# Re-laid split-weight ring buffers with two alignments per slot, and the SBUF rearranged to pay for it

A Trainium2 kernel in raw Bass, reviewed for correctness before it was run.

## The reference

~~~python
import jax, jax.numpy as jnp
from jax import lax
import numpy as np
D_MODEL = 2048
BATCH = 1
SEQ = 256
DEPTH = 2
HEAD_DIM = 64
ATTN_WIDTH = D_MODEL // 2
N_Q_HEADS = ATTN_WIDTH // HEAD_DIM
N_KV_HEADS = N_Q_HEADS // 4
Q_PER_KV = N_Q_HEADS // N_KV_HEADS
KV_WIDTH = N_KV_HEADS * HEAD_DIM
WINDOW = 128
ATTN_BLOCK = 128
SSM_WIDTH = D_MODEL - ATTN_WIDTH
SSM_HEAD_DIM = 64
SSM_HEADS = SSM_WIDTH // SSM_HEAD_DIM
SSM_GROUPS = 4
HEADS_PER_GROUP = SSM_HEADS // SSM_GROUPS
D_STATE = 128
CONV_WIDTH = 4
CHUNK = 128
CONV_CH = SSM_WIDTH + 2 * SSM_GROUPS * D_STATE
MIX_WIDTH = ATTN_WIDTH + SSM_WIDTH
SPLIT_SIZES = (ATTN_WIDTH, KV_WIDTH, KV_WIDTH, SSM_WIDTH, CONV_CH, SSM_HEADS)
IN_PROJ_WIDTH = sum(SPLIT_SIZES)
SPLIT_POINTS = tuple(int(s) for s in np.cumsum(SPLIT_SIZES)[:-1])
D_FF = ((8 * D_MODEL // 3 + 255) // 256) * 256
EPS = 1e-6
DT_MIN = 0.001
DT_MAX = 0.1
kernel_name = 'hybrid_swa_sink_mamba2_parallel_heads'
def rms_norm(x, w):
    xf = x.astype(jnp.float32)
    y = xf * lax.rsqrt(jnp.mean(xf * xf, axis=-1, keepdims=True) + EPS)
    return (y * w.astype(jnp.float32)).astype(x.dtype)
def alibi_slopes():
    h = np.arange(1, N_Q_HEADS + 1, dtype=np.float32)
    return jnp.asarray(np.power(np.float32(2.0), -8.0 * h / N_Q_HEADS), jnp.float32)
def sliding_window_attention(q, k, v, q_norm_w, k_norm_w, sinks):
    b, L = q.shape[0], q.shape[1]
    nb = L // ATTN_BLOCK
    q = rms_norm(q, q_norm_w)
    k = rms_norm(k, k_norm_w)
    qb = q.reshape(b, nb, ATTN_BLOCK, N_KV_HEADS, Q_PER_KV, HEAD_DIM)
    def band(t):
        tb = t.reshape(b, nb, ATTN_BLOCK, N_KV_HEADS, HEAD_DIM)
        prev = jnp.pad(tb, ((0, 0), (1, 0), (0, 0), (0, 0), (0, 0)))[:, :-1]
        return jnp.concatenate([prev, tb], axis=2)
    kb, vb = band(k), band(v)
    scores = jnp.einsum('bnqhgd,bnkhd->bnhgqk', qb, kb,
                        preferred_element_type=jnp.float32) * (HEAD_DIM ** -0.5)
    r = jnp.arange(ATTN_BLOCK)[:, None]
    j = jnp.arange(2 * ATTN_BLOCK)[None, :]
    dist = ATTN_BLOCK + r - j
    key_pos = (jnp.arange(nb)[:, None, None] - 1) * ATTN_BLOCK + j[None]
    valid = (dist >= 0)[None] & (dist < WINDOW)[None] & (key_pos >= 0)
    slopes = alibi_slopes().reshape(N_KV_HEADS, Q_PER_KV)
    bias = -slopes[:, :, None, None] * dist.astype(jnp.float32)
    scores = jnp.where(valid[None, :, None, None], scores + bias, -jnp.inf)
    sink = sinks.astype(jnp.float32).reshape(N_KV_HEADS, Q_PER_KV)[None, None, :, :, None, None]
    m = jnp.maximum(jnp.max(scores, axis=-1, keepdims=True), sink)
    p = jnp.exp(scores - m)
    probs = p / (jnp.sum(p, axis=-1, keepdims=True) + jnp.exp(sink - m))
    out = jnp.einsum('bnhgqk,bnkhd->bnqhgd', probs.astype(vb.dtype), vb)
    return out.reshape(b, L, ATTN_WIDTH)
def causal_depthwise_conv(u, w, bias):
    out = lax.conv_general_dilated(u, w[:, None, :], window_strides=(1,),
                                   padding=[(CONV_WIDTH - 1, 0)],
                                   dimension_numbers=('NWC', 'WIO', 'NWC'),
                                   feature_group_count=u.shape[-1])
    return out + bias
def ssd_chunked(xs, dt, a, bm, cm):
    b, L = xs.shape[0], xs.shape[1]
    nc = L // CHUNK
    x = xs.reshape(b, nc, CHUNK, SSM_GROUPS, HEADS_PER_GROUP, SSM_HEAD_DIM)
    dtc = dt.reshape(b, nc, CHUNK, SSM_GROUPS, HEADS_PER_GROUP)
    bc = bm.reshape(b, nc, CHUNK, SSM_GROUPS, D_STATE)
    cc = cm.reshape(b, nc, CHUNK, SSM_GROUPS, D_STATE)
    cum = jnp.cumsum(dtc * a.reshape(SSM_GROUPS, HEADS_PER_GROUP), axis=2)
    xdt = x * dtc[..., None]
    cum_t = jnp.moveaxis(cum, 2, -1)
    seg = cum_t[..., :, None] - cum_t[..., None, :]
    causal = jnp.tril(jnp.ones((CHUNK, CHUNK), dtype=bool))
    decay = jnp.exp(jnp.where(causal, seg, -jnp.inf))
    cb = jnp.einsum('bclgn,bcsgn->bcgls', cc, bc)
    y_diag = jnp.einsum('bcgkls,bcsgkp->bclgkp', cb[:, :, :, None] * decay, xdt)
    decay_to_end = jnp.exp(cum[:, :, -1:] - cum)
    states = jnp.einsum('bclgn,bclgk,bclgkp->bcgkpn', bc, decay_to_end, xdt)
    chunk_decay = jnp.exp(cum[:, :, -1])
    def step(h, inp):
        s_c, d_c = inp
        return h * d_c[..., None, None] + s_c, h
    init = jnp.zeros((b, SSM_GROUPS, HEADS_PER_GROUP, SSM_HEAD_DIM, D_STATE), states.dtype)
    _, prev = lax.scan(step, init, (jnp.moveaxis(states, 1, 0), jnp.moveaxis(chunk_decay, 1, 0)))
    prev = jnp.moveaxis(prev, 0, 1)
    y_off = jnp.einsum('bclgn,bcgkpn,bclgk->bclgkp', cc, prev, jnp.exp(cum))
    return (y_diag + y_off).reshape(b, L, SSM_HEADS, SSM_HEAD_DIM)
def mamba2_mixer(z, xbc, dt_raw, conv_w, conv_b, dt_bias, a_log, d_skip, norm_w):
    b, L = z.shape[0], z.shape[1]
    xbc = jax.nn.silu(causal_depthwise_conv(xbc, conv_w, conv_b)).astype(jnp.float32)
    xs = xbc[..., :SSM_WIDTH].reshape(b, L, SSM_HEADS, SSM_HEAD_DIM)
    bm = xbc[..., SSM_WIDTH:SSM_WIDTH + SSM_GROUPS * D_STATE].reshape(b, L, SSM_GROUPS, D_STATE)
    cm = xbc[..., SSM_WIDTH + SSM_GROUPS * D_STATE:].reshape(b, L, SSM_GROUPS, D_STATE)
    dt = jax.nn.softplus(dt_raw.astype(jnp.float32) + dt_bias.astype(jnp.float32))
    a = -jnp.exp(a_log.astype(jnp.float32))
    y = ssd_chunked(xs, dt, a, bm, cm) + d_skip.astype(jnp.float32)[:, None] * xs
    g = (y.reshape(b, L, SSM_WIDTH) * jax.nn.silu(z.astype(jnp.float32)))
    g = g.reshape(b, L, SSM_GROUPS, SSM_WIDTH // SSM_GROUPS)
    g = g * lax.rsqrt(jnp.mean(g * g, axis=-1, keepdims=True) + EPS)
    g = g.reshape(b, L, SSM_WIDTH) * norm_w.astype(jnp.float32)
    return g.astype(z.dtype)
def setup_inputs(seed: int = 0) -> dict:
    key = jax.random.key(seed)
    ks = jax.random.split(key, 20)
    f32 = jnp.float32
    def nrm(k, shape, scale):
        return jax.random.normal(k, shape, f32) * scale
    log_dt = jax.random.uniform(ks[9], (DEPTH, SSM_HEADS), f32,
                                float(np.log(DT_MIN)), float(np.log(DT_MAX)))
    dt0 = jnp.exp(log_dt)
    dt_bias = dt0 + jnp.log(-jnp.expm1(-dt0))
    return {
        'x': nrm(ks[0], (BATCH, SEQ, D_MODEL), 1.0),
        'attn_norm_w': 1.0 + nrm(ks[1], (DEPTH, D_MODEL), 0.02),
        'w_in': nrm(ks[2], (DEPTH, D_MODEL, IN_PROJ_WIDTH), D_MODEL ** -0.5),
        'q_norm_w': 1.0 + nrm(ks[3], (DEPTH, HEAD_DIM), 0.02),
        'k_norm_w': 1.0 + nrm(ks[4], (DEPTH, HEAD_DIM), 0.02),
        'sinks': nrm(ks[5], (DEPTH, N_Q_HEADS), 0.5),
        'conv_w': nrm(ks[6], (DEPTH, CONV_WIDTH, CONV_CH), CONV_WIDTH ** -0.5),
        'conv_b': nrm(ks[7], (DEPTH, CONV_CH), 0.02),
        'dt_bias': dt_bias,
        'a_log': jnp.log(jax.random.uniform(ks[8], (DEPTH, SSM_HEADS), f32, 1.0, 16.0)),
        'd_skip': 1.0 + nrm(ks[10], (DEPTH, SSM_HEADS), 0.1),
        'ssm_norm_w': 1.0 + nrm(ks[11], (DEPTH, SSM_WIDTH), 0.02),
        'w_out': nrm(ks[12], (DEPTH, MIX_WIDTH, D_MODEL), MIX_WIDTH ** -0.5),
        'ffn_norm_w': 1.0 + nrm(ks[13], (DEPTH, D_MODEL), 0.02),
        'w_gate': nrm(ks[14], (DEPTH, D_MODEL, D_FF), D_MODEL ** -0.5),
        'w_up': nrm(ks[15], (DEPTH, D_MODEL, D_FF), D_MODEL ** -0.5),
        'w_down': nrm(ks[16], (DEPTH, D_FF, D_MODEL), D_FF ** -0.5),
    }
def reference(x, attn_norm_w, w_in, q_norm_w, k_norm_w, sinks, conv_w, conv_b, dt_bias,
              a_log, d_skip, ssm_norm_w, w_out, ffn_norm_w, w_gate, w_up, w_down):
    b, L = x.shape[0], x.shape[1]
    for l in range(DEPTH):
        h = rms_norm(x, attn_norm_w[l])
        proj = h @ w_in[l]
        q, k, v, z, xbc, dt_raw = jnp.split(proj, SPLIT_POINTS, axis=-1)
        attn = sliding_window_attention(
            q.reshape(b, L, N_Q_HEADS, HEAD_DIM),
            k.reshape(b, L, N_KV_HEADS, HEAD_DIM),
            v.reshape(b, L, N_KV_HEADS, HEAD_DIM),
            q_norm_w[l], k_norm_w[l], sinks[l])
        ssm = mamba2_mixer(z, xbc, dt_raw, conv_w[l], conv_b[l], dt_bias[l], a_log[l],
                           d_skip[l], ssm_norm_w[l])
        mixed = jnp.concatenate([attn.astype(x.dtype), ssm.astype(x.dtype)], axis=-1) @ w_out[l]
        x = (x + mixed).astype(x.dtype)
        h = rms_norm(x, ffn_norm_w[l])
        ff = (jax.nn.silu(h @ w_gate[l]) * (h @ w_up[l])) @ w_down[l]
        x = (x + ff).astype(x.dtype)
    return x
_drawn_inputs = setup_inputs
def setup_inputs(seed=0):
    import zlib
    import numpy as np
    out = dict(_drawn_inputs(seed))
    spreads = {}
    factors = {'q_norm_w': 8.0,
     'k_norm_w': 8.0,
     'sinks': 87.978,
     'ssm_norm_w': 3.326,
     'ffn_norm_w': 3.181}
    for name, (base, spread) in spreads.items():
        noise = np.random.default_rng([zlib.crc32(name.encode()), seed]).standard_normal(out[name].shape)
        drawn = base * np.exp(spread * noise) if base else spread * noise
        out[name] = __import__('jax').numpy.asarray(drawn.astype(out[name].dtype))
    for name, factor in factors.items():
        out[name] = (out[name] * factor).astype(out[name].dtype)
    return out
~~~

## The kernel before

This version failed with a data race:

~~~text
RaceCondition: Single-core race (core 0)
WRITE(w_hi_s_52) without proper synchronization with prior op READ(w_hi) which is DVE instruction #366, but this WRITE is only synchronized with DVE instructions through #361.
Prior Instruction I-20623 : DVE TensorTensor wait:S[hi_split]>=102 out=[dt.float32r@w_lo_set+1024:[[4096, 128], [1, 1024]]] in=[dt.float32@raw_set+1024:[[4096, 128], [1, 1024]], dt.float32@w_hi_set+1024:[[4096, 128], [1, 1024]]] op=AluOpType.subtract  update:S[lo_split]++1
Current Instruction I-17599 : ACT TensorCopy wait:S[pair_used]>=105 out=[dt.float32r@w_hi_s_52_set:[[4096, 128], [1, 1024]]] in=[dt.float32@raw_set:[[4096, 128], [1, 1024]]]  update:S[hi_split]++1
~~~

Parts that the change does not touch are left out, as marked.

~~~python
import math
from contextlib import ExitStack
import concourse.bass as bass
from concourse import mybir
ALU = mybir.AluOpType
ACT = mybir.ActivationFunctionType
F32 = mybir.dt.float32
F32R = mybir.dt.float32r
BF16 = mybir.dt.bfloat16
AX_X = mybir.AxisListType.X
P = 128
N = 512
HEAD = 64
Q_PER_KV = 4
CONV_W = 4
EPS = 1e-6
NEG = -1.0e30
RING = 4
WARM = 12
LEAD = 3
B_, C_ = 2, 3
def hybrid_decoder(nc, x, attn_norm_w, w_in, q_norm_w, k_norm_w, sinks, conv_w, conv_b, dt_bias, a_log,
                   d_skip, ssm_norm_w, w_out, ffn_norm_w, w_gate, w_up, w_down, out):
    DEPTH, D, _ = w_in.shape
    T = x.shape[1] // P
    TOK = T * P
    KT = D // P
    HQ = sinks.shape[1]
    HKV = HQ // Q_PER_KV
    HS = dt_bias.shape[1]
    GROUPS = 4
    HPG = HS // GROUPS
    GW = HPG * HEAD
    FF = w_gate.shape[2]
    FCH = FF // N
    DCH = D // N
    CT = N // P
    PPG = KT // 2
    assert T == 2 and KT == 16 and HQ == 16 and HS == 16 and FF == FCH * N and PPG % RING == 0
    KV_COL = HQ * HEAD
    Z_COL = KV_COL + 2 * HKV * HEAD
    XBC_COL = Z_COL + HS * HEAD
    DT_COL = XBC_COL + conv_b.shape[1]
    IN_COLS = [XBC_COL + N * j for j in range(4)] + [KV_COL, 0, N, Z_COL, Z_COL + N]
    G_IN = len(IN_COLS)
    OUT_ROWS = [0, 2, 4, 8, 10, 6, 12, 14]
    P_OUT = G_IN * PPG
    P_FF = P_OUT + DCH * PPG
    FT = FF // P
    PER_FF = 2 * PPG
    P_DOWN = P_FF + FCH * PER_FF
    DOWN = FT // 2
    PAIRS = P_DOWN + DCH * DOWN
    ALL = DEPTH * PAIRS
    GROUPS_ALL = G_IN + DCH + 2 * FCH + DCH
    def weights_stationary(p):
        return P_FF <= p < P_DOWN
    def bank_of(layer, idx):
        return 2 * ((layer * GROUPS_ALL + idx) % 2)
    def in_bank(layer, g):
        return bank_of(layer, g)
    def out_bank(layer, n):
        return bank_of(layer, G_IN + n)
    def gate_bank(layer, c):
        return bank_of(layer, G_IN + DCH + 2 * c)
    def up_bank(layer, c):
        return bank_of(layer, G_IN + DCH + 2 * c + 1)
    def down_bank(layer, n):
        return bank_of(layer, G_IN + DCH + 2 * FCH + n)
    V_ATTN, V_FFN, V_SSM, V_CB, V_CW = 0, KT, 2 * KT, 2 * KT + 8, 2 * KT + 8 + 16
    V_Q = V_CW + CONV_W * 16
    V_K = V_Q + 1
    VROWS = V_K + 1
    SLOPES = [float(2.0 ** (-8.0 * (h + 1) / HQ)) for h in range(HQ)]
    ctx = ExitStack()
    with ctx:
        def sb(name, shape, dt=F32, align=32):
            return ctx.enter_context(nc.sbuf_tensor(name, shape, dt, align_bytes=align))
        def sem(name):
            return ctx.enter_context(nc.semaphore(name))
        ps = ctx.enter_context(nc.psum_tensor("ps", [P, 8, N], F32))
        dta_ = nc.alloc_sbuf_tensor_at("dta", [P, T, HS], F32, offset=16512)
        dt = nc.alloc_sbuf_tensor_at("dt", [P, T, HS], F32, offset=16512 + 128)
        ncum = nc.alloc_sbuf_tensor_at("ncum", [P, T, HS], F32, offset=16512 + 256)
        raw = sb("raw", [P, RING, 2, N], F32, 512)
        w_hi = sb("w_hi", [P, RING, 2, N], F32R, 512)
        sb("w_gap", [P, 32])
        w_lo = sb("w_lo", [P, RING, 2, N], F32R, 128)
        sb("w_end", [P, 32])
        w_hi_s = nc.alloc_sbuf_tensor_at("w_hi_s", [P, RING, 2, N], F32R, offset=33280 + 64)
        w_lo_s = nc.alloc_sbuf_tensor_at("w_lo_s", [P, RING, 2, N], F32R, offset=33280 + RING * 2 * N * 4 + 128 + 64)
        def split_buffers(p):
            return (w_hi_s, w_lo_s) if weights_stationary(p) else (w_hi, w_lo)
        xr = sb("xr", [P, T, D], F32, 128)
        h_hi = sb("h_hi", [P, KT, TOK], F32R, 128)
        h_lo = sb("h_lo", [P, KT, TOK], F32R, 128)
        stage = sb("stage", [P, 2, T, N])
        ident = sb("ident", [P, P])
        identb = sb("identb", [P, P], BF16)
        tri = sb("tri", [P, P])
        ones = sb("ones", [P, P])
        maskb = sb("maskb", [P, HPG, P], BF16)
        dist = sb("dist", [P, 3 * P])
        MEANS = [D, HEAD, GW]
        numbers = sb("numbers", [P, 8])
        vrows = sb("vrows", [VROWS, P])
        vecs = sb("vecs", [P, VROWS])
        qw = sb("qw", [P, 1])
        dtb = sb("dtb", [P, HS])
        alog = sb("alog", [P, HS])
        dskip = sb("dskip", [P, HS])
        sink = sb("sink", [P, HQ])
        wdt = sb("wdt", [P, KT, HS])
        wdt_s = sb("wdt_s", [P, KT * 2 * HS + P - 2 * HS], F32R)
        wdt_parts = wdt_s[:, 0:KT * 2 * HS].rearrange("p (k a h) -> p k a h", a=2, h=HS)
        ssx = sb("ssx", [P, T, DCH])
        xsum = sb("xsum", [P, T])
        rsv = sb("rsv", [P, T])
        rs = sb("rs", [P, T])
        ssq = sb("ssq", [P, T, 8])
        rqv = sb("rqv", [P, T, 8])
        rq = sb("rq", [P, T, 8])
        ssg = sb("ssg", [P, 2, T, 2])
        rgv = sb("rgv", [P, T, 2])
        rg = sb("rg", [P, T, 2])
        rsb = sb("rsb", [P, TOK])
        ea = sb("ea", [P, HS])
        cums = sb("cums", [P, 3, HS])
        crest = sb("crest", [P, T, HS])
        PIECE = 32
        cpart = sb("cpart", [P, T, 4, PIECE], BF16)
        cumT = sb("cumT", [P, TOK], BF16)
        pick = sb("pick", [P, HS], BF16)
        togo = sb("togo", [P, HS])
        ecum = sb("ecum", [P, HS])
        dte = sb("dte", [P, HS])
        vaug = sb("vaug", [P, T, HKV, HEAD + 1])
        mx = sb("mx", [P, 4, 2, T])
        es = sb("es", [P, 2, 2, T])
        den = sb("den", [P, 2, 2, T])
        TILE = TOK * 4
        at_hi = (229344 - 2 * FT * TILE) // 1024 * 1024
        at_lo = at_hi + FT * TILE
        m_hi = f_hi = nc.alloc_sbuf_tensor_at("f_hi", [P, FT, TOK], F32R, offset=at_hi)
        m_lo = f_lo = nc.alloc_sbuf_tensor_at("f_lo", [P, FT, TOK], F32R, offset=at_lo)
        sp = nc.alloc_sbuf_tensor_at("sp", [P, 6, T, HS], F32, offset=at_lo + FT * TILE)
        dtx = nc.alloc_sbuf_tensor_at("dtx", [P, T, HS], F32, offset=at_lo + FT * TILE + 6 * T * HS * 4)
        free = {at_hi + KT * TILE: at_lo, at_lo + KT * TILE: at_lo + FT * TILE}
        def under(name, shape):
            size = 4 * math.prod(shape[1:])
            for at, end in free.items():
                if at + size <= end:
                    del free[at]
                    free[at + size] = end
                    return nc.alloc_sbuf_tensor_at(name, shape, F32, offset=at)
            raise ValueError(name)
        acc = under("acc", [P, CT, TOK])
        bt = under("bt", [P, GROUPS, TOK])
        ctm = under("ctm", [P, GROUPS, TOK])
        ys = under("ys", [P, T, HS * HEAD])
        kT = under("kT", [P, HKV, TOK])
        qT = under("qT", [P, HQ // 2, TOK])
        sc = under("sc", [P, 2, 2, 3 * P])
        decay = under("decay", [P, 2, HPG, P])
        pT = under("pT", [P, 2, 3 * P])
        btok = under("btok", [P, GROUPS, P])
        xdt = under("xdt", [P, 2, GW])
        dx = under("dx", [P, 2, GW])
        ao = under("ao", [P, 2, T, P])
        xde = under("xde", [P, GW])
        state = under("state", [P, GW])
        dtT = under("dtT", [P, TOK])
        raw_landed = [sem(f"raw_landed{i}") for i in range(RING)]
        hi_split = sem("hi_split")
        lo_split = sem("lo_split")
        pair_used = sem("pair_used")
        act_evac = sem("act_evac")
        mixed_added, down_added = sem("mixed_added"), sem("down_added")
        x_landed = [sem(f"x_landed{n}") for n in range(4)]
        rows_landed = sem("rows_landed")
        params_landed = sem("params_landed")
        set_up, ident_ready, const_ready = sem("set_up"), sem("ident_ready"), sem("const_ready")
        vec_psum, vec_ready = sem("vec_psum"), sem("vec_ready")
        xT_psum, h_hi_ready, h_lo_ready = sem("xT_psum"), sem("h_hi_ready"), sem("h_lo_ready")
        x_squares, x_sums, rs_ready = sem("x_squares"), sem("x_sums"), sem("rs_ready")
        wdt_hi_ready, wdt_lo_ready, dt_psum = sem("wdt_hi_ready"), sem("wdt_lo_ready"), sem("dt_psum")
        dtT_ready, dt_turned = sem("dtT_ready"), sem("dt_turned")
        cpart_ready, cumT_psum, cumT_ready = sem("cpart_ready"), sem("cumT_psum"), sem("cumT_ready")
        dt_abs, dt_exp, dta_ready = sem("dt_abs"), sem("dt_exp"), sem("dta_ready")
        cum_psum, cum_ready, ecum_ready = sem("cum_psum"), sem("cum_ready"), sem("ecum_ready")
        ch_psum, conv_ready, silu_ready = sem("ch_psum"), sem("conv_ready"), sem("silu_ready")
        tok_psum, tok_ready = sem("tok_psum"), sem("tok_ready")
        seg_psum, decay_ready, mt_ready = sem("seg_psum"), sem("decay_ready"), sem("mt_ready")
        xdt_ready, y_psum, state_ready, y_ready = sem("xdt_ready"), sem("y_psum"), sem("state_ready"), sem("y_ready")
        qk_squares, qk_sums, qk_scaled = sem("qk_squares"), sem("qk_sums"), sem("qk_scaled")
        qkT_psum, qkT_ready = sem("qkT_psum"), sem("qkT_ready")
        sc_psum, sc_ready, p_ready, pT_psum = sem("sc_psum"), sem("sc_ready"), sem("p_ready"), sem("pT_psum")
        pT_act, pT_dve, pv_psum, ao_ready = sem("pT_act"), sem("pT_dve"), sem("pv_psum"), sem("ao_ready")
        aoT_psum, ma_hi, ma_lo = sem("aoT_psum"), sem("ma_hi"), sem("ma_lo")
        gated, g_squares, g_normed = sem("gated"), sem("g_squares"), sem("g_normed")
        gT_psum, mg_hi, mg_lo = sem("gT_psum"), sem("mg_hi"), sem("mg_lo")
        rsb_psum, rsb_ready = sem("rsb_psum"), sem("rsb_ready")
        gate_scaled, gate_silu, ff_ready = sem("gate_scaled"), sem("gate_silu"), sem("ff_ready")
# ... lines 204 to 218 left out
        def _(sp):
# ... lines 220 to 224 left out
            def load_rows(layer):
# ... lines 226 to 233 left out
                for at, src in ((V_Q, q_norm_w), (V_K, k_norm_w)):
                    sp.dma_start(vrows[at:at + 1, :].rearrange("o (w d) -> o w d", w=2),
                                 src[one, :].unsqueeze(1).broadcast_to([1, 2, HEAD])).then_inc(rows_landed, 16)
            def store(n):
                sp.wait_ge(down_added, (DEPTH - 1) * DCH + n + 1)
                sp.dma_start(out[0, :, n * N:(n + 1) * N].rearrange("(t p) d -> p t d", p=P),
                             xr[:, :, n * N:(n + 1) * N]).then_inc(stored, 16)
            def source(layer, p):
# ... lines 242 to 248 left out
                    w, r, col = (w_gate, w_up)[q // PPG], 2 * (q % PPG), c * N
                else:
                    n, q = (p - P_DOWN) // DOWN, (p - P_DOWN) % DOWN
                    w, r, col = w_down, 2 * q, n * N
                return w[one, r * P:(r + 2) * P, col:col + N]
            for layer in range(DEPTH):
                for p in range(PAIRS):
                    load_pair(p % RING, layer * PAIRS + p, source(layer, p))
                    if layer == 0 and p == 1:
                        load_rows(0)
                    if layer + 1 < DEPTH and p == P_DOWN - PER_FF:
                        load_rows(layer + 1)
                    if layer == DEPTH - 1 and p >= P_DOWN + DOWN and (p - P_DOWN) % DOWN == 8:
                        store((p - P_DOWN) // DOWN - 1)
            store(DCH - 1)
            sp.wait_ge(stored, DCH * 16)
        @block.gpsimd
        def _(pool):
            own = Steps(pool, pool_step)
            def once(ins, n=[0]):
                n[0] += 1
                ins.then_inc(set_up, 1)
                pool.wait_ge(set_up, n[0])
            for s, credit in ((lo_split, RING), (pair_used, RING)):
                pool.memset(numbers[:, 5:6], 0.0).then_inc(s, credit)
                once(pool.memset(numbers[:, 6:7], 0.0))
            once(pool.memset(ident[:, :], 0.0))
            once(pool.affine_select(out=ident[:, :], in_=ident[:, :], compare_op=ALU.not_equal, fill=1.0, base=0,
                                    pattern=[[-1, P]], channel_multiplier=1))
            pool.memset(numbers[:, 7:8], 0.0).then_inc(ident_ready, 1)
            once(pool.memset(ones[:, :], 1.0))
            once(pool.affine_select(out=tri[:, :], in_=ones[:, :], compare_op=ALU.is_ge, fill=0.0, base=0,
                                    pattern=[[1, P]], channel_multiplier=-1))
            once(pool.tensor_copy(identb[:, :], ident[:, :]))
            load_x(pool, 1)
            once(pool.memset(maskb[:, :, :], 0.0))
            once(pool.affine_select(out=maskb[:, :, :], in_=maskb[:, :, :], compare_op=ALU.is_ge, fill=NEG, base=0,
                                    pattern=[[0, HPG], [1, P]], channel_multiplier=-1))
            once(pool.iota(dist[:, 0:P], pattern=[[1, P]], base=0, channel_multiplier=-1,
                           allow_small_or_imprecise_dtypes=True))
            once(pool.iota(dist[:, P:3 * P], pattern=[[1, 2 * P]], base=-P, channel_multiplier=-1,
                           allow_small_or_imprecise_dtypes=True))
            once(pool.affine_select(out=dist[:, 0:P], in_=dist[:, 0:P], compare_op=ALU.is_ge, fill=NEG, base=0,
                                    pattern=[[-1, P]], channel_multiplier=1))
            once(pool.affine_select(out=dist[:, P:3 * P], in_=dist[:, P:3 * P], compare_op=ALU.is_ge, fill=NEG,
                                    base=P, pattern=[[-1, 2 * P]], channel_multiplier=1))
            once(pool.affine_select(out=dist[:, P:3 * P], in_=dist[:, P:3 * P], compare_op=ALU.is_gt, fill=NEG,
                                    base=0, pattern=[[1, 2 * P]], channel_multiplier=-1))
            for i, value in enumerate([1.0 / n for n in MEANS] + [EPS, -0.5]):
                once(pool.memset(numbers[:, i:i + 1], value))
            once(pool.memset(vaug[:, :, :, HEAD:HEAD + 1], 1.0))
            load_x(pool, 2)
            once(pool.memset(cpart[:, :, :, :], 0.0))
            once(pool.tensor_tensor(crest[:, 0, :], ident[:, 0:HS], ident[:, PIECE:PIECE + HS], ALU.add))
            once(pool.tensor_tensor(pick[:, :], crest[:, 0, :], ident[:, 2 * PIECE:2 * PIECE + HS], ALU.add))
            once(pool.memset(wdt_s[:, KT * 2 * HS:].bitcast(F32), 0.0))
            load_x(pool, 3)
            pool.memset(numbers[:, 7:8], 0.0).then_inc(const_ready, 1)
            for layer in range(DEPTH):
                one = slice(layer, layer + 1)
                for dst, src in ((dtb, dt_bias), (alog, a_log), (dskip, d_skip), (sink, sinks)):
                    pool.dma_start(dst[:, :], src[one, :].partition_broadcast(P)).then_inc(params_landed, 16)
                pool.dma_start(wdt[:, :, :], w_in[one, :, DT_COL:DT_COL + HS].rearrange("o (k p) n -> p (o k) n", p=P)) \
                    .then_inc(params_landed, 16)
                def power(out_, v, total, n, done):
                    def const(i):
                        c = numbers[:, i:i + 1]
                        return c.broadcast_to([P, v.shape[1]]) if len(v.shape) == 2 else \
                            c.unsqueeze(2).broadcast_to([P, v.shape[1], v.shape[2]])
                    own.done(pool.tensor_tensor(v, total, const(MEANS.index(n)), ALU.mult))
                    own.done(pool.tensor_tensor(v, v, const(3), ALU.add))
# ... lines 320 to 322 left out
                def norm_qk(k):
# ... lines 324 to 328 left out
                    for t in range(T):
                        scale = rq[:, t, 0:heads].unsqueeze(2).broadcast_to([P, heads, HEAD])
                        src = st[:, t, 0:heads * HEAD].rearrange("p (h d) -> p h d", d=HEAD)
                        if k == 0:
# ... lines 333 to 338 left out
                def scan_inputs(u):
# ... lines 340 to 342 left out
                    def spread(v):
                        return v.unsqueeze(2).broadcast_to([P, HPG, HEAD])
                    def heads(v):
                        return v.rearrange("p (h d) -> p h d", d=HEAD)
                    if u == 0:
                        pool.wait_ge(tok_ready, layer * 3 + 2)
# ... lines 349 to 358 left out
                def gate(z):
# ... lines 360 to 366 left out
                    for t in range(T):
                        v = ys[:, t, part].rearrange("p (g d) -> p g d", d=GW)
                        last = pool.tensor_tensor(v, v, rg[:, t, :].unsqueeze(2).broadcast_to([P, 2, GW]), ALU.mult)
                        last.then_inc(g_normed, 1)
                for u in (0, 1):
# ... lines 372 to 382 left out
                power(rs[:, :], rsv[:, :], xsum[:, :], D, lambda i: i.then_inc(rs_ready, 1))
        @block.tensor
        def _(pe):
            def products(slot, pair, rows, bank, lhs_hi, lhs_lo, first, last):
                pe.wait_ge(lo_split, pair + (1 + RING))
                for k in range(2):
                    for lhs, w in ((lhs_hi, w_hi), (lhs_lo, w_hi), (lhs_hi, w_lo)):
                        for t in range(T):
                            done = nc.tensor.matmul(ps[:, bank + t, :], lhs[:, rows + k, t * P:(t + 1) * P],
                                                    w[:, slot, k, :],
                                                    start=(first and k == 0 and w is w_hi and lhs is lhs_hi),
                                                    stop=(last and k == 1 and w is w_lo))
                done.then_inc(pair_used, 1)
            def turned(bank, tiles, s, parts=1):
                for i, (at, src) in enumerate(tiles):
                    done = nc.tensor.transpose(ps[0:src.shape[1], bank + at // N, at % N:at % N + src.shape[0]],
                                               src, ident[0:src.shape[0], 0:src.shape[0]])
                    if (i + 1) % (len(tiles) // parts) == 0:
                        done.then_inc(s, 1)
            def chunk_tiles(v, n=CT):
                return [(m * TOK + t * P, v(t)[:, m * P:(m + 1) * P]) for m in range(n) for t in range(T)]
            def turn_x(layer, norm, n):
                if norm == 1:
# ... lines 406 to 412 left out
                turned(4 + 2 * (n % 2), chunk_tiles(lambda t: xr[:, t, n * N:(n + 1) * N]), xT_psum, 2)
            def conv_in(layer, j):
                pe.wait_ge(act_evac, layer * G_IN + (j + 1))
                if j:
                    pe.wait_ge(tok_ready, layer * 3 + j)
                else:
                    pe.wait_ge(h_lo_ready, layer * 16 + 8)
                turned(4, chunk_tiles(lambda t: stage[:, j % 2, t, :]), ch_psum)
            def conv_out(layer, j):
                pe.wait_ge(silu_ready, layer * 4 + (j + 1))
                if j == B_:
                    tiles = [(g * P, bt[:, g, 0:P]) for g in range(GROUPS)]
                else:
                    tiles = [(t * N + m * P, acc[:, m, t * P:(t + 1) * P]) for t in range(T) for m in range(CT)]
                turned(4, tiles, tok_psum)
            def dt_products(layer):
                pe.wait_ge(wdt_lo_ready, layer + 1)
                for k in range(KT):
                    for h in (h_hi, h_lo):
                        done = nc.tensor.matmul(ps[:, 6, 0:TOK], wdt_s[:, k * 2 * HS:k * 2 * HS + P], h[:, k, :],
                                                start=(k == 0 and h is h_hi), stop=(k == KT - 1 and h is h_lo))
                done.then_inc(dt_psum, 1)
            def turn_dt(layer):
                pe.wait_ge(dtT_ready, layer + 1)
                turned(7, [(t * P, dtT[:, t * P:(t + 1) * P]) for t in range(T)], dt_turned)
            def cumulate(layer):
                pe.wait_ge(const_ready, 1)
                pe.wait_ge(dta_ready, layer * 2 + 2)
                for t in range(T):
                    nc.tensor.matmul(ps[:, 6, t * HS:(t + 1) * HS], tri[:, :], dta_[:, t, :], start=True, stop=True)
                nc.tensor.matmul(ps[:, 6, 2 * HS:3 * HS], ones[:, :], dta_[:, 0, :], start=True, stop=True) \
                    .then_inc(cum_psum, 1)
            def turn_cum(layer):
                pe.wait_ge(cpart_ready, layer + 1)
                for t in range(T):
                    last = nc.tensor.matmul(ps[:, 7, t * P:(t + 1) * P],
                                            cpart[:, t, :, :].rearrange("p a h -> p (a h)"), identb[:, :],
                                            start=True, stop=True)
                last.then_inc(cumT_psum, 1)
            def scan_a(layer, u):
                g, c = u // 2, u % 2
                if u == 0:
                    pe.wait_ge(silu_ready, layer * 4 + 4)
                    pe.wait_ge(cum_ready, layer + 1)
                    pe.wait_ge(cumT_ready, layer + 1)
                else:
                    pe.wait_ge(y_ready, layer * 8 + u)
                    pe.wait_ge(state_ready, layer * 4 + (u + 1) // 2)
                nc.tensor.matmul(ps[:, 6, :], identb[:, :], maskb[:, :, :].rearrange("p h l -> p (h l)"),
                                 start=True, stop=False, skip_group_check=True)
                for k in range(HPG):
                    h = g * HPG + k
                    nc.tensor.matmul(ps[:, 6, k * P:(k + 1) * P], pick[:, h:h + 1].broadcast_to([P, P]),
                                     cumT[:, c * P:(c + 1) * P], start=False, stop=(k == HPG - 1), skip_group_check=True)
                cols = slice(c * P, (c + 1) * P)
                nc.tensor.matmul(ps[:, 7, 0:P], bt[:, g, cols], ctm[:, g, cols], start=True, stop=True) \
                    .then_inc(seg_psum, 1)
            def scan_b(layer, u):
                g, c = u // 2, u % 2
                pe.wait_ge(mt_ready, layer * 8 + (u + 1))
                pe.wait_ge(xdt_ready, layer * 20 + (5 * g + 3 + 2 * c))
                for k in range(HPG):
                    nc.tensor.matmul(ps[:, 7, 2 * P + k * HEAD:2 * P + (k + 1) * HEAD], decay[:, u % 2, k, :],
                                     xdt[:, u % 2, k * HEAD:(k + 1) * HEAD], start=True, stop=True)
                if c == 0:
                    if g == 0:
                        pe.wait_ge(tok_ready, layer * 3 + 3)
                    last = nc.tensor.matmul(ps[:, 6, 0:GW], btok[:, g, :], xde[:, :], start=True, stop=True)
                else:
                    pe.wait_ge(state_ready, layer * 4 + (g + 1))
                    last = nc.tensor.matmul(ps[:, 6, 0:GW], ctm[:, g, P:2 * P], state[:, :], start=True, stop=True)
                last.then_inc(y_psum, 1)
            def turn_qk(layer, k):
# ... lines 486 to 496 left out
            def scores(layer, a):
# ... lines 498 to 506 left out
                for half in range(2):
                    rows, j = slice(half * HEAD, (half + 1) * HEAD), 2 * a // Q_PER_KV
                    nc.tensor.matmul(ps[:, 6 + half, 0:P], qT[rows, a, 0:P], kT[rows, j, 0:P], start=True, stop=True)
                    last = nc.tensor.matmul(ps[:, 6 + half, P:3 * P], qT[rows, a, P:2 * P], kT[rows, j, :],
                                            start=True, stop=True)
                last.then_inc(sc_psum, 1)
            def turn_p(layer, a):
# ... lines 514 to 521 left out
            def weigh_v(layer, a):
# ... lines 523 to 530 left out
                for half in range(2):
                    o = [ps[:, 6, (half * T + t) * w:(half * T + t + 1) * w] for t in range(T)]
                    nc.tensor.matmul(o[0], pT[:, half, 0:P], vaug[:, 0, j, :], start=True, stop=True)
                    nc.tensor.matmul(o[1], pT[:, half, P:2 * P], vaug[:, 0, j, :], start=True, stop=False)
                    last = nc.tensor.matmul(o[1], pT[:, half, 2 * P:3 * P], vaug[:, 1, j, :], start=False, stop=True)
                last.then_inc(pv_psum, 1)
            def turn_ao(layer, a):
# ... lines 538 to 546 left out
            def products_turned(slot, pair, rows, bank, first, last):
                pe.wait_ge(lo_split, pair + (1 + RING))
                for k in range(2):
                    for m in range(CT):
                        for h, w in ((h_hi, w_hi_s), (h_lo, w_hi_s), (h_hi, w_lo_s)):
                            done = nc.tensor.matmul(ps[:, bank + m // 2, m % 2 * TOK:(m % 2 + 1) * TOK],
                                                    w[:, slot, k, m * P:(m + 1) * P], h[:, rows + k, :],
                                                    start=(first and k == 0 and w is w_hi_s and h is h_hi and m % 2 == 0),
                                                    stop=(last and k == 1 and w is w_lo_s), skip_group_check=True)
                done.then_inc(pair_used, 1)
            def spread_rs(layer):
                pe.wait_ge(rs_ready, layer * 2 + 2)
                for t in range(T):
                    last = nc.tensor.transpose(ps[:, 6, t * P:(t + 1) * P], rs[:, t:t + 1].broadcast_to([P, P]),
                                               ident[:, :])
                last.then_inc(rsb_psum, 1)
# ... lines 563 to 566 left out
            for _ in range(WARM):
                nc.tensor.matmul(ps[:, 5, 0:P], ident[:, :], ident[:, :], start=True, stop=True)
            for layer in range(DEPTH):
                base = layer * PAIRS
                if layer == 0:
                    turn_vecs(layer)
# ... lines 573 to 575 left out
                for g in range(G_IN):
# ... lines 577 to 582 left out
                    for q in range(PPG):
                        p = g * PPG + q
                        if g == 0:
                            pe.wait_ge(h_lo_ready, layer * 16 + (q + 1))
                        products(q % RING, base + p, 2 * q, in_bank(layer, g), h_hi, h_lo, q == 0, q == PPG - 1)
                        if layer == 0 and p in (0, 2):
                            turn_x(layer, 0, 2 + p // 2)
# ... lines 590 to 615 left out
                for n in range(DCH):
# ... lines 617 to 620 left out
                    for q, r in enumerate(OUT_ROWS):
# ... lines 622 to 624 left out
                        if n == 0 and r >= 8:
                            pe.wait_ge(mg_lo, layer * 4 + (r // 2 - 3))
                        products(q % RING, base + p, r, out_bank(layer, n), m_hi, m_lo, q == 0, q == PPG - 1)
                        if p == 72:
                            turn_p(layer, 7)
# ... lines 630 to 642 left out
                for c in range(FCH):
# ... lines 644 to 647 left out
                    for q in range(PPG):
                        if c == 0:
                            pe.wait_ge(h_lo_ready, layer * 16 + (8 + q + 1))
                        products_turned(q % RING, base + (P_FF + c * PER_FF + q), 2 * q, gate_bank(layer, c),
                                        q == 0, q == PPG - 1)
                        if c == 0 and q == 1:
# ... lines 654 to 658 left out
                    for q in range(PPG):
                        products_turned(q % RING, base + (P_FF + c * PER_FF + PPG + q), 2 * q, up_bank(layer, c),
                                        q == 0, q == PPG - 1)
                        if c == 0 and q == 0:
                            spread_rs(layer)
                for n in range(DCH):
# ... lines 665 to 670 left out
                    for q in range(DOWN):
                        if n == 0 and q % 2 == 0:
                            pe.wait_ge(ff_lo, layer * FCH + (q // 2 + 1))
                        products(q % RING if n % 2 == 0 else (q + 2) % RING, base + (P_DOWN + n * DOWN + q), 2 * q,
                                 down_bank(layer, n), f_hi, f_lo, q == 0, q == DOWN - 1)
                        if layer + 1 < DEPTH and n == 0 and q == 0:
# ... lines 677 to 682 left out
        def _(act):
            own = Steps(act, act_step)
            def split(pair):
                slot = pair % RING
                act.wait_ge(raw_landed[slot], 16 * (pair // RING + 1))
                act.wait_ge(pair_used, pair + 1)
                nc.scalar.copy(split_buffers(pair % PAIRS)[0][:, slot, :, :], raw[:, slot, :, :]).then_inc(hi_split, 1)
            def turned_hi(dst, row, bank, vec, turned_, first, s):
                for b in range(2):
                    act.wait_ge(turned_, first + b)
                    for k in range(2):
                        m = 2 * b + k
                        last = nc.scalar.activation(dst[:, row + m, :], ps[:, bank + b, k * TOK:(k + 1) * TOK],
                                                    ACT.Copy, scale=vecs[:, vec + m:vec + m + 1])
                    last.then_inc(s, 1)
# ... lines 698 to 720 left out
            def evacuate(layer, g):
                act.wait_ge(pair_used, layer * PAIRS + ((g + 1) * PPG + RING))
                if g == 0:
                    act.wait_ge(rs_ready, layer * 2 + 1)
# ... lines 725 to 780 left out
            def ao_hi(layer, a):
                act.wait_ge(aoT_psum, layer * 8 + (a + 1))
                nc.scalar.copy(m_hi[:, a, :], ps[:, 7, 0:TOK]).then_inc(ma_hi, 1)
            def gate_squares(layer, z):
                act.wait_ge(gated, layer * 2 + (z + 1))
# ... lines 786 to 793 left out
            def rsb_out(layer):
                act.wait_ge(rsb_psum, layer + 1)
                nc.scalar.copy(rsb[:, :], ps[:, 6, 0:TOK]).then_inc(rsb_ready, 1)
            def silu_gate(layer, c):
                act.wait_ge(gate_scaled, layer * FCH + c + 1)
# ... lines 799 to 814 left out
            for layer in range(DEPTH):
                base = layer * PAIRS
                for p in range(PAIRS):
                    if base + p + LEAD < ALL:
                        split(base + p + LEAD)
                    if layer == 0 and p in (0, 2):
                        x_hi(layer, 0, 2 + p // 2)
# ... lines 822 to 835 left out
                    if p == 20:
                        act.wait_ge(cumT_psum, layer + 1)
                        nc.scalar.copy(cumT[:, :], ps[:, 7, 0:TOK]).then_inc(cumT_ready, 1)
                    if p == 19:
                        act.wait_ge(cum_ready, layer + 1)
# ... lines 841 to 894 left out
        def _(dve):
            own = Steps(dve, dve_step)
            v_ = nc.vector
            def split_lo(pair):
                slot = pair % RING
                dve.wait_ge(hi_split, pair + 1)
                hi, lo = split_buffers(pair % PAIRS)
# ... lines 902 to 922 left out
            def dt_out(layer):
                dve.wait_ge(const_ready, 1)
                dve.wait_ge(dt_psum, layer + 1)
                v_.tensor_copy(dtT[:, :], ps[:, 6, 0:TOK]).then_inc(dtT_ready, 1)
            def dt_in(layer):
                dve.wait_ge(dt_turned, layer + 1)
# ... lines 929 to 1043 left out
            def add_mixed(layer, n):
                dve.wait_ge(pair_used, layer * PAIRS + (P_OUT + (n + 1) * PPG + RING))
                for t in range(T):
                    v = xr[:, t, n * N:(n + 1) * N]
                    last = v_.tensor_tensor(v, v, ps[:, out_bank(layer, n) + t, :], ALU.add)
                last.then_inc(mixed_added, 1)
            def add_down(layer, n):
                dve.wait_ge(pair_used, layer * PAIRS + (P_DOWN + (n + 1) * DOWN + RING))
                for t in range(T):
                    v = xr[:, t, n * N:(n + 1) * N]
# ... lines 1054 to 1058 left out
            def scale_gate(layer, c):
                if c == 0:
                    dve.wait_ge(rsb_ready, layer + 1)
                dve.wait_ge(pair_used, layer * PAIRS + (P_FF + c * PER_FF + PPG + RING))
                at = gate_bank(layer, c)
                v_.tensor_tensor(by_tile(stage[:, 0]), by_tile(ps[:, at:at + 2, :]),
                                 rsb[:, :].unsqueeze(1).broadcast_to([P, CT, TOK]), ALU.mult).then_inc(gate_scaled, 1)
            def form_ff(layer, c):
                dve.wait_ge(pair_used, layer * PAIRS + (P_FF + (c + 1) * PER_FF + RING))
                dve.wait_ge(gate_silu, layer * FCH + c + 1)
                at = up_bank(layer, c)
# ... lines 1070 to 1143 left out
_INS = ['x', 'attn_norm_w', 'w_in', 'q_norm_w', 'k_norm_w', 'sinks', 'conv_w', 'conv_b', 'dt_bias', 'a_log',
        'd_skip', 'ssm_norm_w', 'w_out', 'ffn_norm_w', 'w_gate', 'w_up', 'w_down']
def kernel(**inputs):
# ... lines 1147 to 1152 left out
    for name in _INS:
        a = _np.ascontiguousarray(inputs[name])
        arrays[f"in_{name}_dram"] = a
        args.append(nc.dram_tensor(f"in_{name}_dram", a.shape, _mybir.dt.from_np(a.dtype), kind="ExternalInput").ap())
    shape = inputs['x'].shape
    args.append(nc.dram_tensor("out_0_dram", shape, _mybir.dt.float32, kind="ExternalOutput").ap())
# ... lines 1159 to 1162 left out
~~~

## The change

Each ring slot of the high and low weight halves gets 32 spare elements, so the moving-operand view and the view shifted by 64 bytes for stationary weights both stay inside the same slot. A pair that changes view therefore touches only bytes that its own slot's credits protect. The extra SBUF is recovered by dropping `ones`, whose place as an all-ones operand is taken by the broadcast last column of `tri`, and by moving `cumT` into the overlay area beneath the feed-forward activations.

~~~diff
--- before.py
+++ after.py
@@ -82,14 +82,14 @@
         dta_ = nc.alloc_sbuf_tensor_at("dta", [P, T, HS], F32, offset=16512)
         dt = nc.alloc_sbuf_tensor_at("dt", [P, T, HS], F32, offset=16512 + 128)
         ncum = nc.alloc_sbuf_tensor_at("ncum", [P, T, HS], F32, offset=16512 + 256)
         raw = sb("raw", [P, RING, 2, N], F32, 512)
-        w_hi = sb("w_hi", [P, RING, 2, N], F32R, 512)
-        sb("w_gap", [P, 32])
-        w_lo = sb("w_lo", [P, RING, 2, N], F32R, 128)
-        sb("w_end", [P, 32])
-        w_hi_s = nc.alloc_sbuf_tensor_at("w_hi_s", [P, RING, 2, N], F32R, offset=33280 + 64)
-        w_lo_s = nc.alloc_sbuf_tensor_at("w_lo_s", [P, RING, 2, N], F32R, offset=33280 + RING * 2 * N * 4 + 128 + 64)
+        w_hi_all = sb("w_hi", [P, RING, 2 * N + 32], F32R, 128)
+        w_lo_all = sb("w_lo", [P, RING, 2 * N + 32], F32R, 128)
+        def shifted(buffer, by):
+            return buffer[:, :, by:by + 2 * N].rearrange("p s (k n) -> p s k n", k=2)
+        w_hi, w_lo = shifted(w_hi_all, 0), shifted(w_lo_all, 0)
+        w_hi_s, w_lo_s = shifted(w_hi_all, 16), shifted(w_lo_all, 16)
         def split_buffers(p):
             return (w_hi_s, w_lo_s) if weights_stationary(p) else (w_hi, w_lo)
         xr = sb("xr", [P, T, D], F32, 128)
         h_hi = sb("h_hi", [P, KT, TOK], F32R, 128)
@@ -97,9 +97,8 @@
         stage = sb("stage", [P, 2, T, N])
         ident = sb("ident", [P, P])
         identb = sb("identb", [P, P], BF16)
         tri = sb("tri", [P, P])
-        ones = sb("ones", [P, P])
         maskb = sb("maskb", [P, HPG, P], BF16)
         dist = sb("dist", [P, 3 * P])
         MEANS = [D, HEAD, GW]
         numbers = sb("numbers", [P, 8])
@@ -128,9 +127,8 @@
         cums = sb("cums", [P, 3, HS])
         crest = sb("crest", [P, T, HS])
         PIECE = 32
         cpart = sb("cpart", [P, T, 4, PIECE], BF16)
-        cumT = sb("cumT", [P, TOK], BF16)
         pick = sb("pick", [P, HS], BF16)
         togo = sb("togo", [P, HS])
         ecum = sb("ecum", [P, HS])
         dte = sb("dte", [P, HS])
@@ -169,8 +167,9 @@
         ao = under("ao", [P, 2, T, P])
         xde = under("xde", [P, GW])
         state = under("state", [P, GW])
         dtT = under("dtT", [P, TOK])
+        cumT = nc.alloc_sbuf_tensor_at("cumT", [P, TOK], BF16, offset=at_lo + FT * TILE - TOK * 4)
         raw_landed = [sem(f"raw_landed{i}") for i in range(RING)]
         hi_split = sem("hi_split")
         lo_split = sem("lo_split")
         pair_used = sem("pair_used")
@@ -275,10 +274,10 @@
             once(pool.memset(ident[:, :], 0.0))
             once(pool.affine_select(out=ident[:, :], in_=ident[:, :], compare_op=ALU.not_equal, fill=1.0, base=0,
                                     pattern=[[-1, P]], channel_multiplier=1))
             pool.memset(numbers[:, 7:8], 0.0).then_inc(ident_ready, 1)
-            once(pool.memset(ones[:, :], 1.0))
-            once(pool.affine_select(out=tri[:, :], in_=ones[:, :], compare_op=ALU.is_ge, fill=0.0, base=0,
+            once(pool.memset(tri[:, :], 1.0))
+            once(pool.affine_select(out=tri[:, :], in_=tri[:, :], compare_op=ALU.is_ge, fill=0.0, base=0,
                                     pattern=[[1, P]], channel_multiplier=-1))
             once(pool.tensor_copy(identb[:, :], ident[:, :]))
             load_x(pool, 1)
             once(pool.memset(maskb[:, :, :], 0.0))
@@ -439,9 +438,9 @@
                 pe.wait_ge(const_ready, 1)
                 pe.wait_ge(dta_ready, layer * 2 + 2)
                 for t in range(T):
                     nc.tensor.matmul(ps[:, 6, t * HS:(t + 1) * HS], tri[:, :], dta_[:, t, :], start=True, stop=True)
-                nc.tensor.matmul(ps[:, 6, 2 * HS:3 * HS], ones[:, :], dta_[:, 0, :], start=True, stop=True) \
+                nc.tensor.matmul(ps[:, 6, 2 * HS:3 * HS], tri[:, P - 1:P].broadcast_to([P, P]), dta_[:, 0, :], start=True, stop=True) \
                     .then_inc(cum_psum, 1)
             def turn_cum(layer):
                 pe.wait_ge(cpart_ready, layer + 1)
                 for t in range(T):
~~~

## The check

The check is the build for the chip, then a run in the instruction-level simulator with its race detector on. The run must end, and the outputs must be finite and agree with the reference within bounds. The ways it can end:

A. it passes
B. a data race: two accesses to the same memory (SBUF, PSUM or DRAM) that nothing orders, a PSUM bank conflict among them
C. a semaphore race: a wait that different increments can meet, or an increment or clear that is not ordered with a wait and can change what the wait sees
D. deadlock or hang: instructions wait on each other for ever, whether the build finds the cycle, the simulator stops, or the run times out
E. NaN or inf turns up in an output or on the way
F. wrong values: finite, but they differ from the reference by more than the check allows
G. a read of memory that was never written or still holds another tile's data, or an access out of bounds
H. the build refuses the kernel: no space, an operand or instruction that the hardware rules do not allow, or a check of the builder such as low-precision accumulation
I. the chip stops the program with an error

## The review, before the run

**Ring views.** A slot is now 2N+32 = 1056 elements. The plain view covers 0..1023 and the shifted view 16..1039. Pair 104, the first stationary pair, writes only inside slot 0. `act.wait_ge(pair_used, pair + 1)` asks for 105, which with the credit of 4 means that pairs 0..100 are used. Pair 100 was the last user of slot 0, and PE consumed it only after `lo_split`, so DVE's read of `w_hi` is covered too. The reported overlap with slot 1 is gone. The `w is w_hi` tests still compare the same Python objects. Safe.

**Space.** `raw` ends at 33280, `w_hi` at 50176 and `w_lo` at 67072, 768 bytes later than before. Removing `ones` and `cumT` returns 1024. The visible stack ends near 137824, below `at_hi` = 138240. Safe.

**`tri` in place of `ones`.** `tri[s, l]` is 1 for l >= s, so column P-1 is all ones. The in-place `affine_select` is ordered by `once`, as it is for `ident`. A broadcast stationary operand is already used with `pick`. Safe.

**`cumT`: least trusted.** Its offset is `at_lo + FT * TILE - TOK * 4`. With FT = 44 and TILE = 1024, `at_hi` = 138240 and `at_lo` = 183296, so `cumT` occupies bytes 227328..227840. The expression fits a belief that `dtT`, allocated last and TOK*4 bytes long, ends the second region.

`under` does `del free[at]` and then `free[at + size] = end`. A Python dict puts the new key last, so the two regions take turns. Region A is 154624..183296 and region B is 199680..228352.

- A: `acc`, `ctm`, `kT`, `sc`, `pT`, `xdt`, `ao`, `xde`, `state`, `dtT`.
- B: `bt` to 203776, `ys` to 211968, `qT` to 220160, `decay` to 224256, `btok` to 226304, `dx` to 228352.

Both regions are exactly full. `dtT` lies at 182272..183296, at the end of A. The last 1024 bytes of B are `dx[:, 1, :]`, and `cumT` covers the first half of it. Plain first fit would have put `dtT` there; this allocator does not.

**Lifetimes.** ACT writes `cumT` at `p == 20`. PE reads `cumT[:, c * P:(c + 1) * P]` in `scan_a` for all eight units of a layer. `dx` is double-buffered for those same units. The count `5 * g + 3 + 2 * c` fits three Pool products for an even unit (`xdt`, `dx`, `xde`) and two for an odd one, so Pool writes `dx[:, 1]` at every odd unit.

`scan_a` waits for `silu_ready`, `cum_ready`, `cumT_ready`, `y_ready` and `state_ready`. Only `scan_b` waits for `xdt_ready`. In the other direction, Pool's shown wait is `tok_ready`. It may also need `ecum_ready`, which ACT appears to raise at p = 19, before the `cumT` copy at p = 20. Nothing shown makes Pool's odd-unit write wait for the `cumT` copy or for the PE reads.

Waiting for a previous unit's `y_ready` would still leave Pool's unit 1 beside `scan_a(1)`. Columns 128..255 of `cumT` are bytes 227584..227840, inside `dx[:, 1]`. The detector compares addresses across tensor names, as the earlier `w_hi_s` against `w_hi` report shows, so it should stop here.

If hidden waits did order everything, units 2..7 would read `dx` data as cumulative sums.

**Other checks.** Against the feed-forward overlay, `cumT` lies in `f_lo` tile 43, which is dead during the scan. No semaphore count or PSUM bank changes, so a new deadlock is unlikely.

Chances: A 4%, B 85%, C 1%, D 1%, E 3%, F 4%, G 1%, H 1%, I 0%.

Forecast: B

## The result

The version failed with a data race.

~~~text
RaceCondition: Single-core race (core 0)
READ(cumT_72) without proper synchronization with prior op WRITE(dx_67) which is Pool instruction #50, but this READ is only synchronized with Pool instructions through #44.
Prior Instruction I-1659 :  PL TensorTensor out=[dt.float32@dx_67_set+256:[[512, 128], [1, 256]]] in=[dt.float32@ys_59_set+1024:[[2048, 128], [1, 256]], dt.float32@dskip_set:[[16, 128], [1, 4], [0, 64]]] op=AluOpType.mult  update:S[xdt_ready]++1
Current Instruction I-2553 :  PE Matmult out=[dt.float32@ps_set+3072:[[4096, 128], [1, 128]]] in=[dt.bfloat16@cumT_72_set:[[256, 128], [1, 128]], dt.bfloat16@pick_set:[[16, 128], [0, 128]]] start_tensor_calc=False stop_tensor_calc=False tile_size=(128, 128) tile_position=(0, 0) 
~~~

## The repair

A later version passed the same check. Against the failing version:

~~~diff
--- before.py
+++ after.py
@@ -138,22 +138,24 @@
         den = sb("den", [P, 2, 2, T])
         TILE = TOK * 4
         at_hi = (229344 - 2 * FT * TILE) // 1024 * 1024
         at_lo = at_hi + FT * TILE
         m_hi = f_hi = nc.alloc_sbuf_tensor_at("f_hi", [P, FT, TOK], F32R, offset=at_hi)
         m_lo = f_lo = nc.alloc_sbuf_tensor_at("f_lo", [P, FT, TOK], F32R, offset=at_lo)
         sp = nc.alloc_sbuf_tensor_at("sp", [P, 6, T, HS], F32, offset=at_lo + FT * TILE)
         dtx = nc.alloc_sbuf_tensor_at("dtx", [P, T, HS], F32, offset=at_lo + FT * TILE + 6 * T * HS * 4)
         free = {at_hi + KT * TILE: at_lo, at_lo + KT * TILE: at_lo + FT * TILE}
+        placed = {}
         def under(name, shape):
             size = 4 * math.prod(shape[1:])
             for at, end in free.items():
                 if at + size <= end:
+                    placed[name] = at
                     del free[at]
                     free[at + size] = end
                     return nc.alloc_sbuf_tensor_at(name, shape, F32, offset=at)
             raise ValueError(name)
         acc = under("acc", [P, CT, TOK])
         bt = under("bt", [P, GROUPS, TOK])
         ctm = under("ctm", [P, GROUPS, TOK])
         ys = under("ys", [P, T, HS * HEAD])
         kT = under("kT", [P, HKV, TOK])
@@ -162,19 +164,19 @@
         decay = under("decay", [P, 2, HPG, P])
         pT = under("pT", [P, 2, 3 * P])
         btok = under("btok", [P, GROUPS, P])
         xdt = under("xdt", [P, 2, GW])
         dx = under("dx", [P, 2, GW])
         ao = under("ao", [P, 2, T, P])
         xde = under("xde", [P, GW])
         state = under("state", [P, GW])
         dtT = under("dtT", [P, TOK])
-        cumT = nc.alloc_sbuf_tensor_at("cumT", [P, TOK], BF16, offset=at_lo + FT * TILE - TOK * 4)
+        cumT = nc.alloc_sbuf_tensor_at("cumT", [P, TOK], BF16, offset=placed["dtT"])
         raw_landed = [sem(f"raw_landed{i}") for i in range(RING)]
         hi_split = sem("hi_split")
         lo_split = sem("lo_split")
         pair_used = sem("pair_used")
         act_evac = sem("act_evac")
         mixed_added, down_added = sem("mixed_added"), sem("down_added")
         x_landed = [sem(f"x_landed{n}") for n in range(4)]
         rows_landed = sem("rows_landed")
         params_landed = sem("params_landed")
~~~

## Which parts matter

Each of these was run through the same check:

- only the part of the repair at lines 147 to 147 (from `def under(name, shape):`) of the failing version: failed with a data race, as before
- the repair without its part at lines 171 to 171 (from `cumT = nc.alloc_sbuf_tensor_at("cumT", [P, TOK], BF16, offset=at_lo + `) of the failing version: failed with a data race, as before

## Why

**The fault.** It is this placement: `cumT = nc.alloc_sbuf_tensor_at("cumT", [P, TOK], BF16, offset=at_lo + FT * TILE - TOK * 4)`. With FT = 44 and TILE = 1024, `at_hi` is 138240 and `at_lo` is 183296. `cumT` therefore starts at 227328 and takes 512 bytes per partition.

Another live buffer owns those bytes. `under` deletes the entry it used and inserts the remainder, so the remainder goes to the end of the dict and the two regions take turns until the second is full. Counting the calls out:

- The second region holds `bt`, `ys`, `qT`, `decay`, `btok` and `dx`. `dx` fills 226304..228352, exactly to the region's end.
- `dtT`, the last call, lands at 182272..183296, the end of the first region.

So `cumT` covers the first half of `dx[:, 1, :]`, which starts at 226304 + 1024 = 227328.

**The message.** The write goes to `dx_67_set+256`, which is `dx[:, 1, :]`. It reads `ys_59_set+1024`, the second token tile, and the first four `dskip` heads, so it belongs to g = 0, c = 1, which is unit 1.

The read takes `cumT` from column 0 with column 0 of `pick`, so h = 0 and c = 0. It is the first `cumT` matmul of `scan_a` for unit 0. Pool had already written unit 1's product when PE made unit 0's read.

`scan_a` for u = 0 waits on `silu_ready`, `cum_ready` and `cumT_ready`. The Pool write increments `xdt_ready`, which in the code shown only `scan_b` awaits. PE is thus synchronized with Pool only through #44, while the write is #50.

A wait would not have cured this. `cumT` is copied once per layer at `p == 20` and read by all eight units, while `dx[:, 1]` is refilled for odd units. The two lifetimes overlap.

**The repair.** The line that cures is `offset=placed["dtT"]`. The repair without it failed with a data race as before, and the part at line 147 alone also failed. `placed = {}` and `placed[name] = at` move nothing; they only supply the address. Writing `at_lo - TOK * 4` gives the same 182272, not run.

This is a cure, because `cumT` no longer shares a byte with `dx`, and it now reuses a buffer that is dead:

- `turn_dt` reads `dtT` before the chain through `dt_turned`, `dta_ready`, `cumulate`, `cpart_ready` and `turn_cum` raises `cumT_psum`. ACT's copy waits for that.
- The next write of `dtT` follows `dve.wait_ge(dt_psum, layer + 1)`. PE raises that in `dt_products` of the next layer, after the previous layer's scan.

The ring slots, the `tri` broadcast and the removal of `ones` are unchanged in the passing version, so they did not cause this failure.

**Not settled.** The message does not say where Pool's write stood relative to ACT's copy of `cumT`, and Pool's waits are partly left out, as are some links of the `dtT` chain above and PE's calls of `dt_products` and `scan_a`. No run shows the size of the numerical error.

## On a chip

It would do harm on a chip: two live buffers share bytes, so Pool's fp32 products replace the bf16 cumulative sums that later `scan_a` matmuls read, and the scan goes wrong without an error. This rests on the addresses in the code and on the Trainium skill's "Trainium Architecture — The Big Picture", which says that the engines run in parallel and that unsynchronized access to the same memory is a real hazard; no chip run is shown.

## The review in hindsight

The review was right in letter and place. The deciding step was to replay `under` call by call: "A Python dict puts the new key last, so the two regions take turns." That put `dtT` at 182272 and `dx` at the end of the second region, and so exposed that the offset named the wrong buffer. The second step was to see that "Only `scan_b` waits for `xdt_ready`", which left PE's reads unordered against Pool's writes.

One detail differs. The review worked its example as Pool's unit 1 beside `scan_a(1)`, with columns 128..255 of `cumT`. The tool caught unit 1's write against the read of the earlier unit 0, with columns 0..127. Both ranges lie inside `dx[:, 1]`, so the conclusion stands.

Its clearing of the ring views, the space and the `tri` broadcast agrees with the later version, which keeps them and passes.

## What to carry to other kernels

When a buffer is moved by hand into a shared arena, compute the absolute byte ranges of everything already there by replaying the allocator, including the order in which it visits its free regions. Better, take the address from the allocation whose space is reused, as `placed["dtT"]` does, than derive it from the arena's end. Then check, for every other tenant of those bytes, that its last read is ordered before the new tenant's first write, and the new tenant's last read before its next write. A buffer filled once and read throughout a loop cannot share bytes with one that is written in that loop while reads of the first remain.
